# A change to a kernel

A Trainium2 kernel in Tile for eight cores. Each change is traced through the code before it is run; then its result is given, and at the end why.

## The inputs

From the reference program:

~~~python
D_MODEL = 1024
BATCH = 1
SEQ = 1024
DEPTH = 1
CHUNK = 64
EPS = 1e-6
GDN_HEADS = 8
GDN_DK = 64
GDN_DV = 64
CONV_K = 4
GDN_QK = GDN_HEADS * GDN_DK
GDN_V = GDN_HEADS * GDN_DV
GDN_CONV_W = 2 * GDN_QK + GDN_V
FOX_HEADS = 8
FOX_DH = 64
FOX_W = FOX_HEADS * FOX_DH
Q_BLOCK = 128
N_BRANCH = 2
SPLIT_SIZES = (GDN_CONV_W, GDN_V, GDN_HEADS, GDN_HEADS,
               FOX_W, FOX_W, FOX_W, FOX_W, FOX_HEADS,
               N_BRANCH * D_MODEL)
D_IN = sum(SPLIT_SIZES)
kernel_name = "hybrid_gdn_fox_gated_merge"
_drawn_inputs = setup_float32
def setup_float32(seed: int = 0) -> dict:
    key = jax.random.key(0)
    ks = jax.random.split(key, 20)
    f32 = jnp.float32
    nrm = lambda k, shape, scale: jax.random.normal(k, shape, f32) * scale
    gain = lambda k, shape: 1.0 + 0.02 * jax.random.normal(k, shape, f32)
    dt = jnp.exp(jax.random.uniform(ks[5], (DEPTH, GDN_HEADS), f32,
                                    math_log(0.001), math_log(0.1)))
    return {
        'x': jax.random.normal(ks[0], (BATCH, SEQ, D_MODEL), f32),
        'norm_w': gain(ks[1], (DEPTH, D_MODEL)),
        'w_in': nrm(ks[2], (DEPTH, D_MODEL, D_IN), D_MODEL ** -0.5),
        'gate_b': nrm(ks[3], (DEPTH, N_BRANCH * D_MODEL), 0.02),
        'conv_w': nrm(ks[4], (DEPTH, CONV_K, GDN_CONV_W), CONV_K ** -0.5),
        'a_log': jnp.log(jax.random.uniform(ks[6], (DEPTH, GDN_HEADS), f32, 1.0, 16.0)),
        'dt_bias': dt + jnp.log(-jnp.expm1(-dt)),
        'gdn_norm_w': gain(ks[7], (DEPTH, GDN_DV)),
        'f_bias': 2.0 + 0.1 * jax.random.normal(ks[8], (DEPTH, FOX_HEADS), f32),
        'fox_qn_w': gain(ks[9], (DEPTH, FOX_DH)),
        'fox_kn_w': gain(ks[10], (DEPTH, FOX_DH)),
        'fox_on_w': gain(ks[11], (DEPTH, FOX_DH)),
        'w_up_gdn': nrm(ks[12], (DEPTH, GDN_V, D_MODEL), GDN_V ** -0.5),
        'w_up_fox': nrm(ks[13], (DEPTH, FOX_W, D_MODEL), FOX_W ** -0.5),
        'w_out': nrm(ks[14], (DEPTH, D_MODEL, D_MODEL), D_MODEL ** -0.5),
        'final_norm_w': gain(ks[15], (D_MODEL,)),
    }
def setup_float32(seed=0):
    import zlib
    import numpy as np
    out = dict(_drawn_inputs(seed))
    spreads = {}
    factors = {'norm_w': 3.235,
     'gate_b': 8.0,
     'gdn_norm_w': 8.0,
     'f_bias': 3.153,
     'fox_qn_w': 8.0,
     'fox_kn_w': 8.0,
     'fox_on_w': 8.0,
     'final_norm_w': 2.86}
    for name, (base, spread) in spreads.items():
        noise = np.random.default_rng([zlib.crc32(name.encode()), seed]).standard_normal(out[name].shape)
        drawn = base * np.exp(spread * noise) if base else spread * noise
        out[name] = __import__('jax').numpy.asarray(drawn.astype(out[name].dtype))
    for name, factor in factors.items():
        out[name] = (out[name] * factor).astype(out[name].dtype)
    return out
def setup_inputs():
    return {k: jnp.asarray(v).astype(jnp.bfloat16) for k, v in setup_float32(0).items()}
~~~

## The kernel

This version passes the check below. Parts that the changes do not touch are left out, as marked.

~~~python
import contextlib
import numpy as np
import concourse.bass as bass
from concourse.libnrt import get_dma_mask_from_physical
from concourse.replica_groups import PhysicalAddress, logical_to_physical_core_id
from concourse import mybir
F32 = mybir.dt.float32
F16 = mybir.dt.float16
BF = mybir.dt.bfloat16
ALU = mybir.AluOpType
ACT = mybir.ActivationFunctionType
AX = mybir.AxisListType
P = 128
NT = 8
S = 1024
D = 1024
EPS = 1e-6
LEVELS = [2, 4, 8, 16, 32, 64]
MLEVELS = [1, 2, 4, 8, 16]
EXPTANH = "exp_and_others"
LNEXP = "natural_log_exp_and_others"
ALL8 = [list(range(8))]
def input_shard_spec():
    c8 = ("core_a", "core_b", "hbm")
    return {"x": (None, c8, None), "a_log": (None, c8), "dt_bias": (None, c8), "f_bias": (None, c8)}
def _consts16():
    k = np.arange(P)[:, None]
    f = np.arange(P)[None, :]
    cols = {}
    parts = []
    def add(name, a):
        cols[name] = (sum(p.shape[1] for p in parts), a.shape[1])
        parts.append(a.astype(np.float32))
# ... lines 34 to 38 left out
def kernel(tc, ins, outs):
    nc = tc.nc
    out = outs[0]
    c16cols, c16np = _consts16()
    identd = nc.inline_tensor(np.concatenate([np.eye(P), np.triu(np.ones((P, P)))], 1).astype(np.float16), name="identconst")
    c16d = nc.inline_tensor(c16np, name="c16const")
    w_in = ins["w_in"]
    V = nc.vector
    A = nc.scalar
    G = nc.gpsimd
    T = nc.tensor
    def dep(a, b, sync=False):
        cls = mybir.DependencyClass.Sync if sync else mybir.DependencyClass.NoSync
        tc.add_manual_dep(a.ins, b.ins.name, mybir.DependencyInfo(cls, mybir.DependencyReason.DATA), reason="order")
    with contextlib.ExitStack() as es:
        es.enter_context(nc.allow_non_contiguous_dma("strided weight slices"))
        es.enter_context(nc.allow_low_precision("fp16 operands"))
        cst = es.enter_context(tc.sbuf_pool(name="cst", bufs=1))
        big = es.enter_context(tc.sbuf_pool(name="big", bufs=1))
        wk = es.enter_context(tc.sbuf_pool(name="wk", bufs=2))
        psg = es.enter_context(tc.psum_pool(name="psg", bufs=4))
        psf = es.enter_context(tc.psum_pool(name="psf", bufs=3))
        psw = es.enter_context(tc.psum_pool(name="psw", bufs=1))
        cnt = [0]
        def pt(shape, dt=F32, f=False):
            cnt[0] += 1
            return (psf if f else psg).tile(shape, dt, tag="f" if f else "g", name="ps%d" % cnt[0])
        tags = {"oall": "wgA", "WK": "Y2", "RT": "Y4", "yTG": "Y8", "mg0": "Y16", "mg1": "craw", "ob": "ysq", "fsq": "trig",
                "zf": "wC", "of": "wA", "yTF": "rn", "fwh": "wB", "ho": "y2", "jk0": "QN", "jk1": "rn", "pT": "hT", "AT": "EB", "yF": "M1"}
        def sb(shape, dt, name, pool=big):
            return pool.tile(shape, dt, name=name, tag=tags.get(name, name))
        def tt(e, o, a, b, op=ALU.mult):
            return e.tensor_tensor(out=o, in0=a, in1=b, op=op)
        def silu2(o, x_, th):
            return V.scalar_tensor_tensor(out=o, in0=th, scalar=1.0, in1=x_, op0=ALU.add, op1=ALU.mult)
        pre0 = A.preload_act_table_set(LNEXP)
        xo = sb([P, D], BF, "xo")
        nc.sync.dma_start(out=xo[:], in_=ins["x"][0])
        ident_t = sb([P, 2 * P], F16, "ident", cst)
        nc.scalar.dma_start(out=ident_t[:], in_=identd[:, :])
        ident = ident_t[:, 0:P]
        tri16 = ident_t[:, P:2 * P]
        normw = sb([P, NT], BF, "normw", cst)
        nc.scalar.dma_start(out=normw[:], in_=ins["norm_w"][0].rearrange("(t p) -> p t", p=P))
        pid_sp = nc.sync.partition_id()
        pid_pl = nc.gpsimd.partition_id()
        wv = w_in[0].rearrange("(t p) c -> p t c", p=P)
        wA = sb([P, NT, 256], BF, "wA")
        wB = sb([P, NT, 128], BF, "wB")
        wC = sb([P, NT, 128], BF, "wC")
        wS = sb([P, NT, 3], BF, "wS")
        def wload(dst, c0, off, w=64, stride=64):
            return nc.sync.dma_start(out=dst[:, :, c0:c0 + w], in_=wv[:, :, bass.ds(pid_sp * stride + off, w)])
        for s in range(2):
# ... lines 93 to 101 left out
        c16 = sb(list(c16np.shape), F16, "c16", cst)
        def c16a(n):
            o, w = c16cols[n]
            return c16[:, o:o + w]
# ... lines 106 to 111 left out
        V.tensor_copy(normf[:], normw[:])
        def ln_(o, a, scale=1.0, bias=None):
            return A.activation(out=o, in_=a, func=ACT.Ln, bias=eps1[:] if bias is None else bias, scale=scale)
        def ex_(o, a, scale=-0.5):
            return A.activation(out=o, in_=a, func=ACT.Exp, scale=scale)
        wrm = sb([P, 512], F16, "wrm")
        G.memset(wrm[:], 0.0)
        so2 = sb([P, 2], F32, "so2")
        jk0 = sb([P, 512], BF, "jk0")
        jk1 = sb([P, 512], BF, "jk1")
        A.activation(out=jk0[:], in_=xo[:, 0:512], func=ACT.Square, accum_out=so2[:, 0:1])
        V.scalar_tensor_tensor(out=jk1[:], in0=xo[:, 512:1024], scalar=1.0, in1=xo[:, 512:1024], op0=ALU.mult, op1=ALU.mult, accum_out=so2[:, 1:2])
# ... lines 124 to 128 left out
        ho = sb([P, D], F16, "ho")
        hTo = [sb([P, 4, P], F16, "hTo%d" % i) for i in range(2)]
        hTt = sb([P, 2, NT, 4, P], F16, "hT")
        hT = [hTt[:, 0], hTt[:, 1]]
# ... lines 133 to 138 left out
        with tc.collective(replica_groups=ALL8, shared_outs=[hTt[:]], sems=2) as cc:
            inc = [cc.remote_dma_broadcast_einops(hT[i], hTo[i][:], remote_sem=cc.sems[i], repeat="R p k f -> S p R k f") for i in range(2)]
            for i in range(2):
                cc.wait_inc(cc.sems[i], inc[i], acquire=[hT[i]])
        wgs = [sb([P, NT, 1024], BF, "wgA"), sb([P, NT, 1024], BF, "wgB")]
        wupF = sb([P, 4, D], BF, "wupF")
# ... lines 145 to 154 left out
        for s in range(2):
            late.append(wload(wC, s * 64, 3088 + 512 * s))
        late.append(nc.sync.dma_start(out=gbT[0:16, :], in_=ins["gate_b"][0].rearrange("(m p) -> m p", p=P)))
        for h in range(2):
            for i in range(2):
                late.append(nc.sync.dma_start(out=wgs[h][:, 4 * i:4 * i + 4, :], in_=wv[:, 4 * i:4 * i + 4, 4120 + 1024 * h:5144 + 1024 * h]))
        for wt, nm in ((wupF, "w_up_fox"), (wupG, "w_up_gdn")):
            wsrc = ins[nm][0].rearrange("(r g q) d -> r q g d", g=4, q=16)
            for r in range(8):
                late.append(nc.sync.dma_start(out=wt[16 * r:16 * r + 16], in_=wsrc[r]))
            if nm == "w_up_fox":
                for i in range(2):
                    late.append(nc.sync.dma_start(out=wo[:, 4 * i:4 * i + 4], in_=ins["w_out"][0].rearrange("(t p) d -> p t d", p=P)[:, 4 * i:4 * i + 4]))
        late.append(nc.sync.dma_start(out=fw[:], in_=ins["final_norm_w"][:].partition_broadcast(P)))
        dep(late[0], own, sync=True)
        for a, b in zip(late[1:], late[:-1]):
            dep(a, b)
        with tc.issue_after(own.ins):
            ones32 = sb([P, P], F32, "ones32", cst)
            V.memset(ones32[:], 1.0)
            id64 = sb([64, 64], F32, "id64", cst)
            V.tensor_copy(id64[:], ident[0:64, 0:64])
            tri32 = sb([P, P], F32, "tri32", cst)
            V.tensor_copy(tri32[:], tri16)
            sm16 = sb([P, P], F16, "sm16", cst)
            V.tensor_scalar(out=sm16[:], in0=tri16, scalar1=-1.0, scalar2=1.0, op0=ALU.mult, op1=ALU.add)
            sm32 = sb([P, P], F32, "sm32", cst)
            V.tensor_scalar(out=sm32[:], in0=tri16, scalar1=-1.0, scalar2=1.0, op0=ALU.mult, op1=ALU.add)
            cwf = sb([P, 2, 4], F32, "cwf", cst)
            V.tensor_copy(cwf[:], cw[:])
            dg = sb([P, 2, 4, P], F16, "dg")
            for g in range(2):
                for k in range(4):
                    V.tensor_scalar(out=dg[:, g, k], in0=ident, scalar1=cwf[:, g, k:k + 1], scalar2=None, op0=ALU.mult)
            blkb = sb([P, P], BF, "blkb", cst)
            blkm = sb([P, P], BF, "blkm", cst)
            for bt, v0, v1 in ((blkb, 64.0, 1.0), (blkm, 1.0 / 64, 1.0 / 64)):
                V.memset(bt[:], 0.0)
                V.memset(bt[0:64, 0:64], v0)
                V.memset(bt[64:128, 64:128], v1)
            craw = sb([P, 2, 4 + S], F16, "craw")
            V.memset(craw[:, :, 0:4], 0.0)
            KN = sb([P, S], F16, "KN")
            V.memset(KN[:], 0.0)
            Ys = []
            for b in LEVELS:
                yb = sb([P, NT, P], F16, "Y%d" % b)
                V.memset(yb[:], 0.0)
                V.tensor_copy(yb[:].rearrange("p t (n two b) -> p t n two b", two=2, b=b)[:, :, :, 1, :],
                              ident.rearrange("p (n two b) -> p n two b", two=2, b=b)[:, :, 1, :].unsqueeze(1).to_broadcast([P, NT, P // (2 * b), b]))
                Ys.append(yb)
            Ms = {}
            for b in MLEVELS:
                Ms[b] = sb([P, NT, P], F16, "M%d" % b)
            kt = sb([P, NT, P], F16, "kt")
            mt = sb([P, NT, P], F16, "mt")
            V.memset(kt[:], 0.0)
            V.memset(mt[:], 0.0)
            vaug = sb([P, NT, 65], F16, "vaug")
# ... lines 214 to 216 left out
            identb = sb([P, P], BF, "identb", cst)
# ... lines 218 to 224 left out
            mneg_kq = sb([P, P], BF, "mneg_kq", cst)
# ... lines 226 to 238 left out
        A.activation(out=nea[:], in_=hpf[:, 0:1], func=ACT.Exp)
        V.tensor_scalar(out=nea[:], in0=nea[:], scalar1=-1.0, scalar2=None, op0=ALU.mult)
        wqk = sb([P, 1], F32, "wqk", cst)
        V.memset(wqk[:], 1.0)
        V.scalar_tensor_tensor(out=wqk[0:64], in0=nqk[:, 0:1], scalar=0.125, in1=nqk[:, 1:2], op0=ALU.mult, op1=ALU.mult)
        pj = {}
        def proj(nm, w, c0, half):
            for h in range(2):
                if half == 0:
                    pj[nm, h] = pt([P, 4, P], f=(nm != "G1"))
                for kk in range(4):
                    T.matmul(pj[nm, h][:], lhsT=w[:, half * 4 + kk, c0:c0 + P], rhs=hT[half][:, 4 * h:4 * h + 4, kk, :],
                             start=(half == 0 and kk == 0), stop=(half == 1 and kk == 3))
        def evac(nm, g, h, e):
            dst = craw[:, g, 4 + h * 512:4 + (h + 1) * 512]
            src = pj[nm, h][:].rearrange("p a b -> p (a b)")
            return A.copy(dst, src) if e is A else V.tensor_copy(dst, src)
        y2 = sb([P, 2, S], F16, "y2")
        ysq = sb([P, S], BF, "ysq")
        QN = sb([P, S], F16, "QN")
        rn = sb([P, S], F16, "rn")
        def conv(g, h):
            p = pt([P, 512], f=(g == 1))
            for k in range(4):
                T.matmul(p[:], lhsT=dg[:, g, k], rhs=craw[:, g, 1 + k + h * 512:1 + k + h * 512 + 512], start=(k == 0), stop=(k == 3))
            th = wk.tile([P, 512], F32, name="th", tag="w32")
            ta = A.activation(out=th[:], in_=p[:], func=ACT.Tanh, scale=0.5)
            sl = slice(h * 512, (h + 1) * 512)
            silu2(y2[:, g, sl], p[:], th[:])
            if g == 0:
                tt(V, ysq[:, sl], y2[:, 0, sl], y2[:, 0, sl])
            return ta
        pwarm = psw.tile([P, 512], F32, tag="w", name="pwarm")
# ... lines 272 to 275 left out
        for t in range(NT):
            for k in range(NT):
                T.matmul(pbaf[:, t], lhsT=hT[k // 4][:, t, k % 4, :], rhs=wS[:, k, :], start=(k == 0), stop=(k == NT - 1))
        proj("G1", wA, 0, 1)
        evac("G1", 0, 0, A)
        evac("G1", 0, 1, V)
        lns = []
        va = sb([P, 3, NT], F32, "va")
        V.tensor_scalar(out=va[:, 0], in0=pbaf[:, :, 0], scalar1=-1.0, scalar2=None, op0=ALU.mult)
        V.tensor_scalar(out=va[:, 1], in0=pbaf[:, :, 1], scalar1=hpf[:, 1:2], scalar2=None, op0=ALU.add)
        V.tensor_scalar(out=va[:, 2], in0=pbaf[:, :, 2], scalar1=hpf[:, 2:3], scalar2=-1.0, op0=ALU.add, op1=ALU.mult)
        e1 = sb([P, 3, NT], F32, "e1")
        V.scalar_tensor_tensor(out=e1[:], in0=va[:], scalar=-1.0, in1=va[:], op0=ALU.mult, op1=ALU.min)
        ex_(e1[:], e1[:], 1.0)
        ln1 = sb([P, 3, NT], F32, "ln1")
        ln0 = ln_(ln1[:], e1[:], bias=1.0)
        dep(ln0, ex0)
        pre_t = A.preload_act_table_set(EXPTANH)
        dep(pre_t, ln0)
        sp = sb([P, 3, NT], F32, "sp")
        V.scalar_tensor_tensor(out=sp[:], in0=va[:], scalar=0.0, in1=ln1[:], op0=ALU.max, op1=ALU.add)
        g8 = sb([P, NT], F32, "g8")
        V.tensor_scalar(out=g8[:], in0=sp[:, 1], scalar1=nea[:], scalar2=None, op0=ALU.mult)
        gsp = sb([P, 2, NT], F16, "gsp")
        V.tensor_scalar(out=gsp[:, 0], in0=g8[:], scalar1=-30000.0, scalar2=None, op0=ALU.max)
        V.scalar_tensor_tensor(out=gsp[:, 1], in0=g8[:], scalar=-30000.0, in1=gsp[:, 0], op0=ALU.max, op1=ALU.subtract)
        trig = sb([P, 2, NT, P], F16, "trig")
        for h in range(2):
            sl = slice(4 * h, 4 * h + 4)
            for i in range(2):
                tt(V, trig[:, i, sl], tri16.unsqueeze(1).to_broadcast([P, 4, P]), gsp[:, i, sl].unsqueeze(2).to_broadcast([P, 4, P]))
        lb = sb([P, 2, NT], F32, "lb")
        V.tensor_scalar(out=lb[:, 0], in0=sp[:, 0], scalar1=-1.0, scalar2=None, op0=ALU.mult)
        V.tensor_scalar(out=lb[:, 1], in0=sp[:, 2], scalar1=-1.0, scalar2=None, op0=ALU.mult)
        tanh1 = [conv(0, h) for h in range(2)]
        pre1 = A.preload_act_table_set(LNEXP)
        for t_ in tanh1:
            dep(t_, pre_t)
            dep(pre1, t_)
        for h in range(2):
            sl = slice(h * 512, (h + 1) * 512)
            p = pt([P, 512])
            T.matmul(p[:], lhsT=blkb[:], rhs=ysq[:, sl], start=True, stop=True)
            rl = wk.tile([P, 512], F32, name="rl", tag="w32")
            lns.append(ln_(rl[:], p[:], bias=epsv[:]))
            ex_(rn[:, sl], rl[:])
            tt(V, KN[0:64, sl], y2[64:128, 0, sl], rn[64:128, sl])
            tt(V, QN[:, sl], y2[:, 0, sl], rn[:, sl])
        E = sb([P, NT, P], F16, "E")
        EB = sb([P, NT, P], F16, "EB")
        AT = sb([P, NT, P], F16, "AT")
        N = sb([P, NT, P], F16, "N")
        X = sb([P, NT, P], F16, "X")
        U = sb([P, NT, P], F16, "U")
        halves = [slice(0, 4), slice(4, 8)]
        pes = [pt([P, 4, P]) for _ in range(2)]
        pks = [pt([P, 4, P]) for _ in range(2)]
        for h in range(2):
            for t in range(4):
                for i in range(2):
                    T.matmul(pes[h][:, t], lhsT=sm16[:], rhs=trig[:, i, 4 * h + t], start=(i == 0), stop=(i == 1))
            for t in range(4):
                A.activation(out=EB[:, 4 * h + t], in_=pes[h][:, t], func=ACT.Exp, bias=lb[:, 0, 4 * h + t:4 * h + t + 1])
        for h in range(2):
            for t in range(4):
                ts = slice((4 * h + t) * P, (4 * h + t + 1) * P)
                T.matmul(pks[h][:, t], lhsT=KN[:, ts], rhs=KN[:, ts], start=True, stop=True)
            sl = halves[h]
            tt(V, N[:, sl], pks[h][:], EB[:, sl])
            tt(V, Ms[1][:, sl], N[:, sl], c16a("m1").unsqueeze(1).to_broadcast([P, 4, P]))
            tt(V, U[:, sl], Ms[1][:, sl], ident.unsqueeze(1).to_broadcast([P, 4, P]), ALU.add)
            tt(V, Ms[2][:, sl], N[:, sl], c16a("m2").unsqueeze(1).to_broadcast([P, 4, P]))
        for h in range(2):
            ex_(E[:, halves[h]], pes[h][:], 1.0)
        for h in range(2):
            p = pt([P, 4, P], F16)
            for t in range(4):
                x0 = T.transpose(p[:, t], U[:, 4 * h + t], ident)
            A.copy(X[:, halves[h]], p[:])
        for b in (4, 8, 16):
            for h in range(2):
                sl = slice(4 * h, 4 * h + 4)
                tt(V if b == 4 else G, Ms[b][:, sl], N[:, sl], c16a("m%d" % b).unsqueeze(1).to_broadcast([P, 4, P]))
        beta = sb([P, NT], F32, "beta")
        ex_(beta[:], sp[:, 0], -1.0)
        bsc = sb([P, NT, 2], F32, "bsc")
        V.tensor_scalar(out=bsc[:, :, 0], in0=beta[:], scalar1=0.5, scalar2=None, op0=ALU.mult)
        V.tensor_scalar(out=bsc[:, :, 1], in0=beta[:], scalar1=-1.0, scalar2=None, op0=ALU.mult)
        pg = pt([P, 3, NT], f=True)
        T.matmul(pg[:, 0], lhsT=tri32[:], rhs=g8[:], start=True, stop=True)
        T.matmul(pg[:, 1], lhsT=sm32[:], rhs=g8[:], start=True, stop=True)
        T.matmul(pg[:, 2], lhsT=ones32[:], rhs=g8[:], start=True, stop=True)
        eg = sb([P, 3, NT], F32, "eg")
        ex_(eg[:], pg[:], 1.0)
        VK = sb([P, NT, P], F16, "VK")
        qg = sb([P, NT, 64], F16, "qg")
        ktl = sb([P, NT, 64], F16, "ktl")
        zg = sb([P, NT, 64], F32, "zg")
        tanh2 = []
        glI = sb([64, NT, 64], F32, "glI")
        def bc(a, n=NT):
            return a.unsqueeze(2).to_broadcast([P, n, 64])
        def fill_qk():
            p = pt([P, NT, P], F16, f=True)
            for t in range(NT):
                T.transpose(p[:, t], QN[:, t * P:(t + 1) * P], ident)
            tt(V, qg[:], p[:, :, 0:64], bc(eg[:, 0]))
            tt(V, VK[:, :, 64:128], p[:, :, 64:128], bc(eg[:, 0]))
            tt(V, ktl[:], p[:, :, 64:128], bc(eg[:, 1]))
        def fill_at(h):
            sl = slice(4 * h, 4 * h + 4)
            tt(G, E[:, sl], E[:, sl], tri16.unsqueeze(1).to_broadcast([P, 4, P]))
            p = pt([P, 4, P], f=True)
            for t in range(4):
                ts = slice((4 * h + t) * P, (4 * h + t + 1) * P)
                T.matmul(p[:, t], lhsT=KN[:, ts], rhs=QN[:, ts], start=True, stop=True)
            tt(V, AT[:, sl], p[:], E[:, sl])
            if h:
                tt(G, glI[:], id64[:].unsqueeze(1).to_broadcast([64, NT, 64]), eg[0:64, 2].unsqueeze(2).to_broadcast([64, NT, 64]))
        def fill_conv():
            tanh2.extend(conv(1, h) for h in range(2))
        def fill_vz():
            p = pt([P, NT, P], F16, f=True)
            for t in range(NT):
                T.transpose(p[:, t], y2[:, 1, t * P:(t + 1) * P], ident)
            A.copy(VK[:, :, 0:64], p[:, :, 0:64])
            V.scalar_tensor_tensor(out=zg[:], in0=p[:, :, 64:128], scalar=0.5, in1=nw[:, 0:1].to_broadcast([P, NT, 64]), op0=ALU.mult, op1=ALU.mult)
        fills = {2: (fill_qk, fill_conv), 4: (fill_vz,), 8: (lambda: fill_at(0), lambda: fill_at(1))}
        proj("G2", wA, 128, 0)
        proj("G2", wA, 128, 1)
        for h in range(2):
            evac("G2", 1, h, V if h else A)
        proj("F1", wB, 0, 0)
        proj("F1", wB, 0, 1)
        QP = sb([P, S], F16, "QP")
        KB = sb([P, S], F16, "KB")
        for h in range(2):
            sl = slice(h * 512, (h + 1) * 512)
            src = pj["F1", h][:].rearrange("p a b -> p (a b)")
            fsq_ = wk.tile([P, 512], BF, name="fxsq", tag="wbf")
            A.activation(out=fsq_[:], in_=src, func=ACT.Square)
            p = pt([P, 512], f=True)
            T.matmul(p[:], lhsT=blkm[:], rhs=fsq_[:], start=True, stop=True)
            rf = wk.tile([P, 512], F32, name="rf", tag="w32f")
            lns.append(ln_(rf[:], p[:]))
            ex_(rf[:], rf[:])
            V.scalar_tensor_tensor(out=QP[:, sl], in0=src, scalar=wqk[:], in1=rf[:], op0=ALU.mult, op1=ALU.mult)
            G.tensor_copy(KB[0:64, sl], QP[64:128, sl])
        pre_d = A.preload_act_table_set(EXPTANH)
        for l_ in lns:
            dep(l_, pre1)
            dep(pre_d, l_)
        ptok = sb([P, NT, P], F32, "ptok")
        for tp in range(2):
            p = pt([P, 4, P], f=True)
            for t in range(4):
                for k in range(NT):
                    T.matmul(p[:, t], lhsT=hT[k // 4][:, 4 * tp + t, k % 4, :], rhs=wC[:, k, :], start=(k == 0), stop=(k == NT - 1))
            A.copy(ptok[:, 4 * tp:4 * tp + 4], p[:])
        oq = c16cols["aq"][0]
        ok = c16cols["ak"][0]
        G.tensor_copy(QP[64:128, :], c16[64:128, oq:oq + 1].to_broadcast([64, S]))
        G.tensor_copy(KB[96:128, :], c16[96:128, ok:ok + 1].to_broadcast([32, S]))
        def hilo(dst, src, c0):
            V.tensor_scalar(out=dst[:, :, c0], in0=src, scalar1=-1.0 / 64, scalar2=None, op0=ALU.mult)
            r = wk.tile([P, NT], F32, name="hl")
            V.scalar_tensor_tensor(out=r[:], in0=dst[:, :, c0], scalar=-64.0, in1=src, op0=ALU.mult, op1=ALU.subtract)
            V.tensor_copy(dst[:, :, c0 + 1], r[:])
        lf = lb[:, 1]
        pc = pt([P, NT], f=True)
        T.matmul(pc[:], lhsT=tri32[:], rhs=lf, start=True, stop=False)
        for d in range(1, NT):
            T.matmul(pc[:, d:NT], lhsT=ones32[:], rhs=lf[:, 0:NT - d], start=False, stop=(d == NT - 1))
        hilo(kt, pc[:], 64)
        p = pt([P, NT, P], F16, f=True)
        for t in range(NT):
            T.transpose(p[:, t], kt[:, t], ident)
        A.copy(KB[64:96, :], p[64:96].rearrange("p a b -> p (a b)"))
        G.tensor_copy(vaug[:, :, 0:64], ptok[:, :, 0:64])
        pT = sb([P, NT, S], F16, "pT")
        of = sb([P, NT, 65], F32, "of")
        exps = []
        def pass1(i):
            for c in range(0, (i + 1) * P, 512):
                w = min(512, (i + 1) * P - c)
                last = c + w == (i + 1) * P
                p = pt([P, 512], f=True)
                T.matmul(p[:, 0:w], lhsT=QP[:, i * P:(i + 1) * P], rhs=KB[:, c:c + w], start=True, stop=not last)
                if last:
                    T.matmul(p[:, w - P:w], lhsT=identb[:], rhs=mneg_qk[:], start=False, stop=True)
                V.reduce_max(out=mx[:, i, c // 512:c // 512 + 1], in_=p[:, 0:w], axis=AX.X)
        def maxrows():
            m8 = sb([P, NT], F32, "m8")
            V.reduce_max(out=m8[:], in_=mx[:], axis=AX.X)
            hilo(mt, m8[:], 96)
            p = pt([P, NT, P], F16, f=True)
            for t in range(NT):
                T.transpose(p[:, t], mt[:, t], ident)
            A.copy(QP[96:128, :], p[96:128].rearrange("p a b -> p (a b)"))
        def pass2(j):
            for c in range(j * P, S, 512):
                w = min(512, S - c)
                first = c == j * P
                p = pt([P, 512], f=True)
                T.matmul(p[:, 0:w], lhsT=KB[:, j * P:(j + 1) * P], rhs=QP[:, c:c + w], start=True, stop=not first)
                if first:
                    T.matmul(p[:, 0:P], lhsT=identb[:], rhs=mneg_kq[:], start=False, stop=True)
                exps.append(ex_(pT[:, j, c:c + w], p[:, 0:w], 1.0))
        def pv(jg):
            p = pt([P, 4, 65], f=True)
            for i in range(4 * jg, 4 * jg + 4):
                for j in range(i + 1):
                    T.matmul(p[:, i - 4 * jg], lhsT=pT[:, j, i * P:(i + 1) * P], rhs=vaug[:, j], start=(j == 0), stop=(j == i))
            A.copy(of[:, 4 * jg:4 * jg + 4], p[:])
        steps = [lambda i=i: pass1(i) for i in range(NT)] + [maxrows]
        steps += [lambda j=j: pass2(j) for j in range(4)] + [lambda: pv(0)]
        steps += [lambda j=j: pass2(j) for j in range(4, 8)] + [lambda: pv(1)]
        steps.reverse()
        def fox(n=1):
            for _ in range(n):
                if steps:
                    steps.pop()()
        for li, b in enumerate(LEVELS):
            Y = Ys[li]
            nb_ = P // (2 * b)
            def part(ap, odd):
                return ap.rearrange("p (n two b) -> p n two b", two=2, b=b)[:, :, odd, :]
            def part4(ap, odd):
                return ap.rearrange("p t (n two b) -> p t n two b", two=2, b=b)[:, :, :, odd, :]
            py = [pt([P, 4, nb_, b]) for _ in range(2)]
            for h in range(2):
                for t in range(4):
                    T.matmul(py[h][:, t], lhsT=(Ms[b] if b < 32 else N)[:, 4 * h + t], rhs=part(X[:, 4 * h + t], 0), start=True, stop=True)
                if b < 32:
                    A.copy(part4(Y[:, halves[h]], 0), py[h][:])
                else:
                    for o in range(nb_):
                        rows = slice((2 * o + 1) * b, (2 * o + 2) * b)
                        A.mul(Y[rows, halves[h], 2 * o * b:(2 * o + 1) * b], py[h][rows, :, o, :], -1.0)
            for h in range(2):
                sl = halves[h]
                if b != 64:
                    p2 = pt([P, 4, nb_, b])
# ... lines 519 to 521 left out
                    xe = part4(X[:, sl], 0)
                    tt(V, xe, p2[:], xe, ALU.add)
                p = pt([P, 4, nb_, b])
                for t in range(4):
                    n = 4 * h + t
                    T.matmul(p[:, t], lhsT=Y[:, n], rhs=part(U[:, n], 1), start=True, stop=True)
                A.copy(part4(U[:, sl], 1), p[:])
            for f_ in fills.get(b, ()):
                f_()
            fox(2)
        WK = sb([P, NT, P], F16, "WK")
        RT = sb([64, NT, P], F16, "RT")
        PTm = sb([64, NT, 64], F16, "PTm")
        for h in range(2):
            sl = slice(4 * h, 4 * h + 4)
            p = pt([P, 4, P])
            for t in range(4):
                n = 4 * h + t
                T.matmul(p[:, t], lhsT=U[:, n], rhs=VK[:, n], start=True, stop=True)
            tt(V, WK[:, sl].rearrange("p t (a d) -> p t a d", a=2), p[:].rearrange("p t (a d) -> p t a d", a=2), bsc[:, sl].unsqueeze(3).to_broadcast([P, 4, 2, 64]))
            p = pt([64, 4, 64])
            for t in range(4):
                n = 4 * h + t
                T.matmul(p[:, t], lhsT=WK[:, n, 64:128], rhs=ktl[:, n], start=True, stop=True)
            tt(V, PTm[:, sl], p[:], glI[:, sl], ALU.add)
            p = pt([64, 4, P])
            for t in range(4):
                n = 4 * h + t
                T.matmul(p[:, t], lhsT=qg[:, n], rhs=ident, start=True, stop=False)
                T.matmul(p[:, t], lhsT=WK[:, n, 64:128], rhs=AT[:, n], start=False, stop=True)
            A.copy(RT[:, sl], p[:])
            fox(2)
        St = sb([64, NT, 64], F16, "St")
        yG = sb([P, NT, 64], F16, "yG")
        lnG = []
        ogs = []
        for h in range(2):
            for n in range(4 * h, 4 * h + 4):
                if n < NT - 1:
                    p = pt([64, 64])
                    T.matmul(p[:], lhsT=ktl[:, n], rhs=WK[:, n, 0:64], start=True, stop=(n == 0))
                    if n > 0:
                        T.matmul(p[:], lhsT=PTm[:, n], rhs=St[:, n], start=False, stop=True)
                    V.tensor_copy(St[:, n + 1], p[:])
                fox()
# ... lines 567 to 572 left out
            gsq = wk.tile([P, 4, 64], F32, name="gsq", tag="wgs")
            A.activation(out=gsq[:], in_=og[:], func=ACT.Square)
            tt(V, zg[:, sl], zg[:, sl], og[:])
            gs = wk.tile([P, 4], F32, name="gs")
# ... lines 577 to 579 left out
            tt(V, yG[:, sl], zg[:, sl], bc(gs[:], 4))
        def send_y(ysrc, nm):
            yT = sb([64, NT, P], F16, "yT" + nm)
            p_ = pt([64, NT, P], F16, f=(nm == "F"))
            for t in range(NT):
                T.transpose(p_[:, t], ysrc[:, t], ident)
            V.tensor_copy(yT[:, 0:4], p_[:, 0:4])
            A.copy(yT[:, 4:8], p_[:, 4:8])
            yr = sb([P, 4, P], F16, "yr" + nm)
            with tc.collective(replica_groups=ALL8, shared_outs=[yr[:]], sems=1) as cc:
# ... lines 590 to 592 left out
            return yr
        fox(99)
        zf = sb([P, NT, 64], F32, "zf")
        gts = [A.activation(out=zf[:], in_=ptok[:, :, 64:128], func=ACT.Tanh, scale=0.5)] + tanh2
        gt = sb([P, 16, P], F32, "gt")
        for mh in (2, 3, 0, 1):
            p = psw.tile([P, 4, P], F32, tag="w", name="pgate%d" % mh)
            for mm in range(4):
                m = 4 * mh + mm
                dep(T.matmul(p[:, mm], lhsT=gbT[:], rhs=ident[:, m:m + 1].to_broadcast([P, P]), start=True, stop=False), x0)
                for k in range(NT):
                    T.matmul(p[:, mm], lhsT=wgs[m // 8][:, k, (m % 8) * P:(m % 8 + 1) * P], rhs=hTo[k // 4][:, k % 4], start=False, stop=(k == NT - 1))
            gts.append(A.activation(out=gt[:, 4 * mh:4 * mh + 4], in_=p[:], func=ACT.Tanh, scale=0.5))
        pre2 = A.preload_act_table_set(LNEXP)
        for t_ in gts:
            dep(t_, pre_d)
            dep(pre2, t_)
        for e_ in exps:
            dep(pre2, e_)
        for l_ in lnG:
            dep(l_, pre2)
        silu2(zf[:], ptok[:, :, 64:128], zf[:])
        V.scalar_tensor_tensor(out=zf[:], in0=zf[:], scalar=0.5, in1=nw[:, 1:2].to_broadcast([P, NT, 64]), op0=ALU.mult, op1=ALU.mult)
        tt(V, zf[:], zf[:], of[:, :, 0:64])
        fsq = sb([P, NT, 64], F32, "fsq")
        A.activation(out=fsq[:], in_=of[:, :, 0:64], func=ACT.Square)
        fs = sb([P, NT], F32, "fs")
        V.tensor_reduce(out=fs[:], in_=fsq[:], axis=AX.X, op=ALU.add)
        fl = sb([P, NT], F32, "fl")
        V.scalar_tensor_tensor(out=fl[:], in0=of[:, :, 64], scalar=64 * EPS, in1=of[:, :, 64], op0=ALU.mult, op1=ALU.mult)
        tt(V, fs[:], fs[:], fl[:], ALU.add)
        dep(A.activation(out=fs[:], in_=fs[:], func=ACT.Ln, scale=1.0 / 64), pre2)
        ex_(fs[:], fs[:])
        yF = sb([P, NT, 64], F16, "yF")
        tt(V, yF[:], zf[:], bc(fs[:]))
        yrF = send_y(yF, "F")
        yrG = send_y(yG, "G")
        acc = [pt([P, 512], f=True) for _ in range(2)]
        for e in range(2):
            T.matmul(acc[e][:], lhsT=ident2[:], rhs=xo[:, e * 512:(e + 1) * 512], start=True, stop=False)
        mgs = {}
        for br, wt, yr in ((1, wupF, yrF), (0, wupG, yrG)):
# ... lines 635 to 648 left out
        for e in range(2):
            jk = wk.tile([P, 512], BF, name="jk", tag="wbf")
# ... lines 651 to 655 left out
        fwh = sb([P, D], BF, "fwh")
        G.tensor_scalar(out=fwh[:], in0=fw[:], scalar1=0.5, scalar2=None, op0=ALU.mult)
# ... lines 658 to 684 left out
~~~

## The check

Each version is built for the chip and then run in the instruction-level simulator with its race detector on. The run must end, and the outputs must be finite and agree with the reference within bounds. A version can fail by a data race, a semaphore race, a deadlock, NaN or inf, wrong values, a read of memory that it has not written, or a refusal by the build. The simulator fills memory that was never written with NaN and refuses most reads of bytes that still belong to an earlier tile. Tile gives a tile its slot at its first write; tiles of one tag take their slots in the order in which the code first writes them, while other ready work may be reordered; a deadlock over slots is found when the kernel is built.

## Change 1, to the kernel above

~~~diff
--- before.py
+++ after.py
@@ -64,7 +64,7 @@
             cnt[0] += 1
             return (psf if f else psg).tile(shape, dt, tag="f" if f else "g", name="ps%d" % cnt[0])
         tags = {"oall": "wgA", "WK": "Y2", "RT": "Y4", "yTG": "Y8", "mg0": "Y16", "mg1": "craw", "ob": "ysq", "fsq": "trig",
-                "zf": "wC", "of": "wA", "yTF": "rn", "fwh": "wB", "ho": "y2", "jk0": "QN", "jk1": "rn", "pT": "hT", "AT": "EB", "yF": "M1"}
+                "zf": "wC", "of": "wA", "yTF": "rn", "fwh": "wB", "ho": "y2", "jk0": "QN", "jk1": "rn", "pT": "hT", "yF": "M1"}
         def sb(shape, dt, name, pool=big):
             return pool.tile(shape, dt, name=name, tag=tags.get(name, name))
         def tt(e, o, a, b, op=ALU.mult):
@@ -176,14 +176,12 @@
             V.tensor_copy(id64[:], ident[0:64, 0:64])
             tri32 = sb([P, P], F32, "tri32", cst)
             V.tensor_copy(tri32[:], tri16)
-            sm16 = sb([P, P], F16, "sm16", cst)
-            V.tensor_scalar(out=sm16[:], in0=tri16, scalar1=-1.0, scalar2=1.0, op0=ALU.mult, op1=ALU.add)
             sm32 = sb([P, P], F32, "sm32", cst)
             V.tensor_scalar(out=sm32[:], in0=tri16, scalar1=-1.0, scalar2=1.0, op0=ALU.mult, op1=ALU.add)
             cwf = sb([P, 2, 4], F32, "cwf", cst)
             V.tensor_copy(cwf[:], cw[:])
             dg = sb([P, 2, 4, P], F16, "dg")
-            for g in range(2):
+            for g in range(1):
                 for k in range(4):
                     V.tensor_scalar(out=dg[:, g, k], in0=ident, scalar1=cwf[:, g, k:k + 1], scalar2=None, op0=ALU.mult)
             blkb = sb([P, P], BF, "blkb", cst)
@@ -299,14 +297,15 @@
         gsp = sb([P, 2, NT], F16, "gsp")
         V.tensor_scalar(out=gsp[:, 0], in0=g8[:], scalar1=-30000.0, scalar2=None, op0=ALU.max)
         V.scalar_tensor_tensor(out=gsp[:, 1], in0=g8[:], scalar=-30000.0, in1=gsp[:, 0], op0=ALU.max, op1=ALU.subtract)
-        trig = sb([P, 2, NT, P], F16, "trig")
-        for h in range(2):
-            sl = slice(4 * h, 4 * h + 4)
-            for i in range(2):
-                tt(V, trig[:, i, sl], tri16.unsqueeze(1).to_broadcast([P, 4, P]), gsp[:, i, sl].unsqueeze(2).to_broadcast([P, 4, P]))
         lb = sb([P, 2, NT], F32, "lb")
         V.tensor_scalar(out=lb[:, 0], in0=sp[:, 0], scalar1=-1.0, scalar2=None, op0=ALU.mult)
         V.tensor_scalar(out=lb[:, 1], in0=sp[:, 2], scalar1=-1.0, scalar2=None, op0=ALU.mult)
+        pg = pt([P, 3, NT], f=True)
+        T.matmul(pg[:, 0], lhsT=tri32[:], rhs=g8[:], start=True, stop=True)
+        T.matmul(pg[:, 1], lhsT=sm32[:], rhs=g8[:], start=True, stop=True)
+        T.matmul(pg[:, 2], lhsT=ones32[:], rhs=g8[:], start=True, stop=True)
+        ebias = sb([P, NT], F32, "ebias")
+        tt(V, ebias[:], lb[:, 0], pg[:, 0], ALU.subtract)
         tanh1 = [conv(0, h) for h in range(2)]
         pre1 = A.preload_act_table_set(LNEXP)
         for t_ in tanh1:
@@ -321,7 +320,6 @@
             ex_(rn[:, sl], rl[:])
             tt(V, KN[0:64, sl], y2[64:128, 0, sl], rn[64:128, sl])
             tt(V, QN[:, sl], y2[:, 0, sl], rn[:, sl])
-        E = sb([P, NT, P], F16, "E")
         EB = sb([P, NT, P], F16, "EB")
         AT = sb([P, NT, P], F16, "AT")
         N = sb([P, NT, P], F16, "N")
@@ -333,9 +331,10 @@
         for h in range(2):
             for t in range(4):
                 for i in range(2):
-                    T.matmul(pes[h][:, t], lhsT=sm16[:], rhs=trig[:, i, 4 * h + t], start=(i == 0), stop=(i == 1))
-            for t in range(4):
-                A.activation(out=EB[:, 4 * h + t], in_=pes[h][:, t], func=ACT.Exp, bias=lb[:, 0, 4 * h + t:4 * h + t + 1])
+                    T.matmul(pes[h][:, t], lhsT=gsp[:, i, 4 * h + t:4 * h + t + 1].to_broadcast([P, P]), rhs=tri16, start=(i == 0), stop=False)
+                T.matmul(pes[h][:, t], lhsT=identb[:], rhs=mneg_kq[:], start=False, stop=True)
+            for t in range(4):
+                A.activation(out=EB[:, 4 * h + t], in_=pes[h][:, t], func=ACT.Exp, bias=ebias[:, 4 * h + t:4 * h + t + 1])
         for h in range(2):
             for t in range(4):
                 ts = slice((4 * h + t) * P, (4 * h + t + 1) * P)
@@ -345,8 +344,6 @@
             tt(V, Ms[1][:, sl], N[:, sl], c16a("m1").unsqueeze(1).to_broadcast([P, 4, P]))
             tt(V, U[:, sl], Ms[1][:, sl], ident.unsqueeze(1).to_broadcast([P, 4, P]), ALU.add)
             tt(V, Ms[2][:, sl], N[:, sl], c16a("m2").unsqueeze(1).to_broadcast([P, 4, P]))
-        for h in range(2):
-            ex_(E[:, halves[h]], pes[h][:], 1.0)
         for h in range(2):
             p = pt([P, 4, P], F16)
             for t in range(4):
@@ -358,15 +355,11 @@
                 tt(V if b == 4 else G, Ms[b][:, sl], N[:, sl], c16a("m%d" % b).unsqueeze(1).to_broadcast([P, 4, P]))
         beta = sb([P, NT], F32, "beta")
         ex_(beta[:], sp[:, 0], -1.0)
-        bsc = sb([P, NT, 2], F32, "bsc")
-        V.tensor_scalar(out=bsc[:, :, 0], in0=beta[:], scalar1=0.5, scalar2=None, op0=ALU.mult)
-        V.tensor_scalar(out=bsc[:, :, 1], in0=beta[:], scalar1=-1.0, scalar2=None, op0=ALU.mult)
-        pg = pt([P, 3, NT], f=True)
-        T.matmul(pg[:, 0], lhsT=tri32[:], rhs=g8[:], start=True, stop=True)
-        T.matmul(pg[:, 1], lhsT=sm32[:], rhs=g8[:], start=True, stop=True)
-        T.matmul(pg[:, 2], lhsT=ones32[:], rhs=g8[:], start=True, stop=True)
         eg = sb([P, 3, NT], F32, "eg")
         ex_(eg[:], pg[:], 1.0)
+        eneg = sb([P, NT], F32, "eneg")
+        V.tensor_scalar(out=eneg[:], in0=eg[:, 0], scalar1=-1.0, scalar2=None, op0=ALU.mult)
+        tt(V, eg[:, 1], eg[:, 1], beta[:])
         VK = sb([P, NT, P], F16, "VK")
         qg = sb([P, NT, 64], F16, "qg")
         ktl = sb([P, NT, 64], F16, "ktl")
@@ -380,25 +373,35 @@
             for t in range(NT):
                 T.transpose(p[:, t], QN[:, t * P:(t + 1) * P], ident)
             tt(V, qg[:], p[:, :, 0:64], bc(eg[:, 0]))
-            tt(V, VK[:, :, 64:128], p[:, :, 64:128], bc(eg[:, 0]))
+            tt(V, VK[:, :, 64:128], p[:, :, 64:128], bc(eneg[:]))
             tt(V, ktl[:], p[:, :, 64:128], bc(eg[:, 1]))
         def fill_at(h):
             sl = slice(4 * h, 4 * h + 4)
-            tt(G, E[:, sl], E[:, sl], tri16.unsqueeze(1).to_broadcast([P, 4, P]))
             p = pt([P, 4, P], f=True)
             for t in range(4):
                 ts = slice((4 * h + t) * P, (4 * h + t + 1) * P)
                 T.matmul(p[:, t], lhsT=KN[:, ts], rhs=QN[:, ts], start=True, stop=True)
-            tt(V, AT[:, sl], p[:], E[:, sl])
+            tt(V, AT[:, sl], p[:], EB[:, sl])
             if h:
                 tt(G, glI[:], id64[:].unsqueeze(1).to_broadcast([64, NT, 64]), eg[0:64, 2].unsqueeze(2).to_broadcast([64, NT, 64]))
         def fill_conv():
-            tanh2.extend(conv(1, h) for h in range(2))
+            cv = sb([P, S], F16, "cv")
+            for h in range(2):
+                sl = slice(h * 512, (h + 1) * 512)
+                for k in range(4):
+                    src = craw[:, 1, 1 + k + h * 512:1 + k + h * 512 + 512]
+                    if k == 0:
+                        G.tensor_scalar(out=cv[:, sl], in0=src, scalar1=cwf[:, 1, 0:1], scalar2=None, op0=ALU.mult)
+                    else:
+                        G.scalar_tensor_tensor(out=cv[:, sl], in0=src, scalar=cwf[:, 1, k:k + 1], in1=cv[:, sl], op0=ALU.mult, op1=ALU.add)
+                th = wk.tile([P, 512], F32, name="th", tag="w32")
+                tanh2.append(A.activation(out=th[:], in_=cv[:, sl], func=ACT.Tanh, scale=0.5))
+                silu2(y2[:, 1, sl], cv[:, sl], th[:])
         def fill_vz():
             p = pt([P, NT, P], F16, f=True)
             for t in range(NT):
                 T.transpose(p[:, t], y2[:, 1, t * P:(t + 1) * P], ident)
-            A.copy(VK[:, :, 0:64], p[:, :, 0:64])
+            A.mul(VK[:, :, 0:64], p[:, :, 0:64], 0.5)
             V.scalar_tensor_tensor(out=zg[:], in0=p[:, :, 64:128], scalar=0.5, in1=nw[:, 0:1].to_broadcast([P, NT, 64]), op0=ALU.mult, op1=ALU.mult)
         fills = {2: (fill_qk, fill_conv), 4: (fill_vz,), 8: (lambda: fill_at(0), lambda: fill_at(1))}
         proj("G2", wA, 128, 0)
@@ -538,7 +541,7 @@
             for t in range(4):
                 n = 4 * h + t
                 T.matmul(p[:, t], lhsT=U[:, n], rhs=VK[:, n], start=True, stop=True)
-            tt(V, WK[:, sl].rearrange("p t (a d) -> p t a d", a=2), p[:].rearrange("p t (a d) -> p t a d", a=2), bsc[:, sl].unsqueeze(3).to_broadcast([P, 4, 2, 64]))
+            A.copy(WK[:, sl], p[:])
             p = pt([64, 4, 64])
             for t in range(4):
                 n = 4 * h + t
~~~

### Trace

1. Hunks in order.
 - Tag map: `"AT": "EB"` goes, so AT gets its own slot.
 - Constants: `sm16` removed; `dg` is filled for g=0 only.
 - `trig` removed; `pg` moves up, still in the PSUM "f" ring; new `ebias` [P,8] F32.
 - `E` removed.
 - `pes` is now three matmuls per t, with a broadcast stationary operand and a mask; the EB bias is `ebias`.
 - The exp into E and `bsc` are removed; `eneg` is new; `eg[:, 1]` is multiplied by beta.
 - `VK` right half uses `eneg`; `AT` uses EB; `fill_conv` runs on GpSimd through new `cv`; `VK` left half is scaled by 0.5.
 - `WK` becomes a plain ScalarE copy.

2. Does the new decay equal the old one? Old: `sm16[k,p]` is 1 for k>p and `trig[k,f]` is g[k] for k<=f, so pes[p,f] sums g over p<k<=f. New: every column of the stationary is g[k] and rhs is `tri16`, so pes[p,f]=cum[f] on every p, plus `mneg_kq[p,f]`. The bias is `lb[:, 0]` minus `pg[:, 0]`, and `pg[:, 0]` with `tri32` as lhsT gives cum[p]. The exponent is cum[f]-cum[p]+log beta[p]. For p=3, f=5 that is g4+g5; for p=f it is 0. It agrees on the upper triangle.

3. Is the mask the right way round? `pass2` puts keys on partitions (`lhsT=KB`) and queries on columns (`rhs=QP`), and adds `mneg_kq` through `identb` on the diagonal block. It therefore masks p>f and leaves the diagonal, which is the triangle `tri16` kept for E. Its fill is in lines left out. The masked exponent has a positive cum[f]-cum[p]; the drawn a_log gives factors up to 16 and small softplus values, so roughly a thousand per 128 tokens. The mask's magnitude is not printed, but it must suppress attention logits scaled by gains of 8 twice over.

4. Does the unmasked N of the old kernel matter? Old EB held beta below the diagonal; new EB holds about zero. N reaches levels 32 and 64 unmasked, but only rows `(2 * o + 1) * b` onwards are copied, and X's even columns live in the even block, so only p<f entries count. At b=64, o=0: p in 0..63, rows 64..127. Levels below 32 go through `c16a` masks. The lower triangle was never consumed.

5. Precision of the difference. `gsp` is an fp16 high part plus an fp16 residual, about 22 bits; products accumulate in fp32, and `pg` is an fp32 matmul. With |cum| near 1000 the cancellation costs around 1e-4 in the exponent. That is below the fp16 rounding of EB.

6. Accumulation flags. For t=0, i=0 has start, i=1 and the mask accumulate, and stop comes on the mask; then t=1 starts in the same 2 KiB bank. The Trainium skill's PSUM page says a first matmul clears the bits of the whole bank and not the data. Group t is finished before t+1 starts, and columns are disjoint, so nothing is lost at t=3 either. An fp16 step followed by a bf16 step in one group also occurs in `pass1`; each matmul's own operands share a dtype.

7. Is the broadcast stationary legal? `gsp[:, i, ...:+1].to_broadcast([P, P])` has column step 0. The TensorE page of the Trainium skill gives fast weight load a column step from -1,023 to 1,024 elements, which contains 0. Partition step is one row. No printed rule refuses it.

8. Beta bookkeeping. Old WK was beta[p] times 0.5 (left) or -1 (right). New: left 0.5 is in `A.mul(VK..., 0.5)`, -1 is in `eneg`, beta is gone from WK. Consumers contract over the token partition: `ktl` with `eg[:, 1]` times beta, `AT` with EB's beta[p]. PTm=(WK right)^T ktl: -1 and beta once. RT: qg plus WK right times AT: same. The state matmul `ktl`×`WK[:, n, 0:64]`: 0.5 and beta once. The output matmul is left out (567 to 572); with AT against WK it would carry the same factors. No factor is doubled.

9. Order of in-place `eg[:, 1]` times beta: `ex_(beta...)`, `ex_(eg...)`, then V; `fill_qk` reads later. `eg[0:64, 2]` is untouched. `eneg` is written before `fill_qk`. Closed by Tile's tracking of those tiles.

10. AT and EB lifetimes. `fill_at` reads EB while writing AT, so a shared slot would be circular; the map no longer shares it. For N, EB is read earlier. AT's first write is in `fill_at(0)`, columns 0..3, then 4..7, all before RT.

11. PSUM ring "f", three slots. `pg` is now first written before `conv(0)`, which uses the "g" ring (`f=(g == 1)`), as do `rl`, `pes`, `pks` and the X transposes. No printed "f" tile is first written between `pg` and `ex_(eg...)`; the next are the two G2 tiles. The eg read frees pg without needing them. In "g", pes loses its late E readers, so its slots come free sooner. No cycle appears.

12. `fill_conv`: who writes cv first? k=0 writes all 512 columns by `G.tensor_scalar`, k=1..3 accumulate in place at identical positions. At h=0, k=0 src is columns 1..512; at h=1, k=3 it is 516..1027, the end of 4+S=1028. Zeros 0..3 come from the memset; group 1 from `evac("G2", 1, h, ...)`, called before the level loop. Each Q7 core stays on its own partitions, so consecutive Pool instructions do not cross cores. The fp16 running sum rounds at 2^-11 per step.

13. Is `G.scalar_tensor_tensor` legal? Operands are all SBUF, so GpSimd's ban on PSUM is met; the scalar is a [P,1] F32 column. Other printed Pool calls are tensor_scalar, tensor_tensor, tensor_copy and memset. The Trainium skill does not say whether this form is accepted on Pool; this remains the open risk.

14. Tanh ordering. `tanh2.append` stores the activation as `conv` returned it; `dep(t_, pre_d)` and `dep(pre2, t_)` still cover it. `th` keeps tag w32 with two slots, read by `silu2` before reuse. `dg[:, 1]` has no reader left, since `conv(1, h)` is gone. Unwritten bytes stay unread.

15. Space: out go E 2048, half of the trig slot (fsq needs 2048), sm16 256, bsc 64; in come AT 2048, cv 2048, ebias and eneg 64 before padding. There is no growth. `WK` copy shapes are [P,4,128] on both sides.

16. Weighing: algebra, masks, flags, slots and ordering close on printed lines, but for the mask's fill and the output matmul, which are left out. The riskiest new access is GpSimd's in-place accumulation into `cv`, closed for data by the k=0 `G.tensor_scalar`; acceptance of that opcode on Pool stays uncertain, with a build refusal as the leading failure. The forecast is a pass.

Verdict before the run: it passes the check (chance of passing: 62 in 100).

### Result

The version was refused by the build.

~~~text
ValueError: I-763: Engine Pool is invalid for TensorScalarPtr instruction. Must be DVE. A scalar_tensor_tensor runs only on the Vector engine (DVE), and the compiler refuses the program. Use nc.vector.scalar_tensor_tensor
~~~

## Trying a fix

Step 13 named this risk: I-763 rejects `G.scalar_tensor_tensor` in `fill_conv`, a TensorScalarPtr on Pool that must run on DVE. The three accumulating taps need `V`; the first tap, a plain `G.tensor_scalar`, can stay on Pool. No other printed `G` call has this form.

~~~diff
--- before.py
+++ after.py
@@ -394,5 +394,5 @@
                         G.tensor_scalar(out=cv[:, sl], in0=src, scalar1=cwf[:, 1, 0:1], scalar2=None, op0=ALU.mult)
                     else:
-                        G.scalar_tensor_tensor(out=cv[:, sl], in0=src, scalar=cwf[:, 1, k:k + 1], in1=cv[:, sl], op0=ALU.mult, op1=ALU.add)
+                        V.scalar_tensor_tensor(out=cv[:, sl], in0=src, scalar=cwf[:, 1, k:k + 1], in1=cv[:, sl], op0=ALU.mult, op1=ALU.add)
                 th = wk.tile([P, 512], F32, name="th", tag="w32")
                 tanh2.append(A.activation(out=th[:], in_=cv[:, sl], func=ACT.Tanh, scale=0.5))
~~~

VectorE accepts this form, and Tile makes it wait for the Pool write of `cv`; operands, positions and slots stay the same. The refusal may have hidden others: a Pool `tensor_scalar` with a [P,1] column, the broadcast stationary in `pes`, or the values from left-out lines that read `WK` and `AT`. The algebra of steps 2 and 8 and the space count of step 15 make a pass more likely than not. Chance of passing: 82 in 100.

The patched version passed the check.

The run confirms the move: with the three later taps of each half on `V`, the build accepts the program and its values pass; it was not run on a chip. The first tap stays on Pool, so its per-partition scalar is accepted there. The patch cures the fault and gives up most of the Pool work. Returning group 1 to `conv(1, h)` would also avoid the form, if `dg` is refilled.

## Why change 1 failed

The deciding rule comes from the message: the build accepts `scalar_tensor_tensor` only on the Vector engine. Data, shapes and ordering play no part. Before the change, group 1 went through `conv(1, h)`, whose four taps are TensorE matmuls, and every printed `scalar_tensor_tensor` was issued from `V`.

On a chip. The build refuses this version, so no program exists and nothing reaches a chip.

The trace in hindsight. Step 13 asked the right question, "Is `G.scalar_tensor_tensor` legal?", but checked only that the operands lie in SBUF and that the scalar is a [P,1] column. Operand placement does not settle which engine has the opcode. Step 16 then named a build refusal as the leading failure, and still forecast a pass at 62.

The code held a hint: every other printed `scalar_tensor_tensor` is issued from `V`, including in `silu2` and `hilo`, while Pool gets `memset`, `tensor_copy`, `tensor_tensor` and `tensor_scalar`. Step 13 listed those kinds of Pool call and left the comparison unused. That is a hint and not proof; the message supplies the rule.

The patched version keeps all printed lines of the new decay, beta and `WK` algebra and passes, so the conclusion of step 16 on those parts agrees with the run.

Step 11 has a slip: `rl` is an SBUF tile from `wk`; the PSUM tile in the "g" ring is the `p` it is computed from. Its conclusion about the rings stands. Step 2 has another: having written the exponent with log beta[p], it gives g4+g5 and 0 as worked values, which are cum[f]-cum[p] alone; each lacks log beta[p]. The agreement it claims on the upper triangle is not affected.

To carry over. When a change moves work to Pool, check that the engine accepts each instruction form, apart from where its operands lie: `scalar_tensor_tensor` is accepted only on the Vector engine.
